# A change to a kernel

A Trainium2 kernel in Tile for eight cores. Each change is traced through the code before it is run; then its result is given, and at the end why.

## The inputs

From the reference program:

~~~python
D_MODEL = 1024
BATCH = 1
SEQ = 2048
DEPTH = 1
CHUNK = 64
D_MIX = D_MODEL
M_WIDTH = D_MIX // 2
M_HEADS = 4
M_HEAD_DIM = M_WIDTH // M_HEADS
M_CONV = 4
F_WIDTH = D_MIX // 4
F_HEADS = 4
F_HEAD_DIM = F_WIDTH // F_HEADS
Q_BLOCK = 128
C_WIDTH = D_MIX - M_WIDTH - F_WIDTH
C_GROUPS = 4
C_KERNEL = 31
RMS_EPS = 1e-6
LN_EPS = 1e-5
IN_WIDTHS = (M_WIDTH, M_WIDTH, M_WIDTH, M_WIDTH, M_WIDTH, M_HEADS, M_HEADS,
             F_WIDTH, F_WIDTH, F_WIDTH, F_WIDTH, F_HEADS,
             C_WIDTH, C_WIDTH, C_WIDTH)
D_IN = 5 * M_WIDTH + 2 * M_HEADS + 4 * F_WIDTH + F_HEADS + 3 * C_WIDTH
kernel_name = "hybrid_mlstm_fox_conformer_adaln"
_first_inputs = setup_float32
_narrow_inputs = setup_float32
~~~

The reference program's inputs, by name, type and shape, before any split over the cores:

~~~text
x: bfloat16 [1, 2048, 1024]
c: bfloat16 [1, 1024]
norm_g: bfloat16 [1, 1024]
w_ada: bfloat16 [1, 1024, 3072]
b_ada: bfloat16 [1, 3072]
w_in: bfloat16 [1, 1024, 4364]
b_in: bfloat16 [1, 4364]
m_conv_w: bfloat16 [1, 4, 1024]
m_conv_b: bfloat16 [1, 1024]
m_hn_g: bfloat16 [1, 512]
c_dw_w: bfloat16 [1, 31, 256]
c_dw_b: bfloat16 [1, 256]
c_ln_g: bfloat16 [1, 256]
c_ln_b: bfloat16 [1, 256]
w_out: bfloat16 [1, 1024, 1024]
final_g: bfloat16 [1024]
~~~

## The kernel

This version passes the check below. Parts that the changes do not touch are left out, as marked.

~~~python
import math
from concourse import mybir
import concourse.bass as bass
from concourse.libnrt import ArmIdentity
from concourse.kernels.custom_comms.operand import get_peer_info
AF = mybir.ActivationFunctionType
ALU = mybir.AluOpType
AX = mybir.AxisListType
BF = mybir.dt.bfloat16
F32 = mybir.dt.float32
NEG = -1.0e30
GROUPS = [list(range(8))]
def input_shard_spec():
    ax = ("core_a", "core_b", "hbm")
    return {"w_ada": (None, None, ax), "b_ada": (None, ax)}
def kernel(tc, ins, outs):
    nc = tc.nc
    V, S, P, T = nc.vector, nc.scalar, nc.gpsimd, nc.tensor
    pid = nc.partition_id()
    hf = pid % 2
    hd = pid // 2
    x, w_in, b_in = ins["x"][0], ins["w_in"][0], ins["b_in"]
# ... lines 23 to 29 left out
    with ExitStack() as es:
# ... lines 31 to 33 left out
        dram = es.enter_context(tc.tile_pool(name="dr", bufs=1, space=bass.MemoryType.DRAM))
        def sb(shape, dt, name, **kw):
            return pool.tile(shape, dt, name=name, **kw)
        def psA(name, dt=F32, shape=None):
            return pA.tile(shape or ([128, 512] if dt == F32 else [128, 1024]), dt, name=name, tag="A")
        def psB(name, shape=None):
            return pB.tile(shape or [128, 2, 512], F32, name=name, tag="B")
# ... lines 41 to 54 left out
        def ldx(b, j):
            nc.sync.dma_start(
                out=xs[:, b * 4 + 2 * j:b * 4 + 2 * j + 2, :],
                in_=x[ds(off[b] + j * 256, 256), :].rearrange("(j p) f -> p j f", p=128))
        def ldw(dst, c0, n, w, j):
            for i in range(j):
                with nc.allow_non_contiguous_dma(reason="weight columns"):
                    nc.sync.dma_start(out=dst[:, :, i * w:(i + 1) * w],
                                      in_=w_in.rearrange("(k p) n -> p k n", p=128)[:, :, ds(hd * w + (c0 + i * n), w)])
# ... lines 64 to 66 left out
        NB = 4364
# ... lines 68 to 87 left out
        dw2 = sb([31, 2, 64], BF, "dw2")
        def pick(dst, c0, n, w, j, row=None):
            V.tensor_copy(dst.rearrange("p (j w) -> p j w", w=w),
                          (rowt if row is None else row)[:, c0:c0 + n * j].rearrange("p (j n) -> p j n", n=n)[:, :, ds(hd * w, w)])
        def picks():
            pick(brow[:, 0:384], 1024, 512, 128, 3)
# ... lines 94 to 119 left out
        P.affine_select(out=triu[:], in_=onesF[:], compare_op=ALU.is_ge, fill=0.0, base=0,
                        pattern=[[1, 128]], channel_multiplier=-1)
# ... lines 122 to 127 left out
        P.affine_select(out=mq[:], in_=zer[:], compare_op=ALU.is_ge, fill=NEG, base=0,
                        pattern=[[-1, 128]], channel_multiplier=1)
        P.affine_select(out=mk[:], in_=zer[:], compare_op=ALU.is_ge, fill=NEG, base=0,
                        pattern=[[1, 128]], channel_multiplier=-1)
# ... lines 132 to 152 left out
        def rsqrt(dst, src, eps, w, p=128):
            P.tensor_scalar(out=dst, in0=src, scalar1=eps, scalar2=None, op0=ALU.add)
            P.tensor_tensor(dst, dst, mhalf[0:p, :].to_broadcast([p, w]), ALU.pow)
        es.enter_context(tc.manual_schedule(engines={mybir.EngineType.PE, mybir.EngineType.DVE,
# ... lines 157 to 163 left out
        cs = sb([128, 8], BF, "cs")
        V.scalar_tensor_tensor(out=cs[:], in0=cth[:], scalar=1.0, in1=C1[:, 0:8], op0=ALU.add, op1=ALU.mult)
        ss = sb([128, 9], F32, "ss")
        rr = sb([128, 9], F32, "rr")
# ... lines 168 to 174 left out
        def sumsq(i, src, n):
            if i % 2 == 0:
                S.activation(junk[0:n, :], src, AF.Square, accum_out=ss[0:n, i:i + 1])
            else:
                V.scalar_tensor_tensor(out=junk2[0:n, :], in0=src, scalar=1.0, in1=src, op0=ALU.mult, op1=ALU.mult,
                                       accum_out=ss[0:n, i:i + 1])
        def apply_r(i, src, dst, n):
            V.tensor_scalar(out=dst, in0=src, scalar1=rr[0:n, i:i + 1], scalar2=32.0, op0=ALU.mult, op1=ALU.mult)
        def tposes(b):
            for k2 in range(4):
# ... lines 185 to 190 left out
                for kk in range(2):
                    k = 2 * k2 + kk
                    if kk == 0:
                        V.tensor_scalar(out=hT[:, k, b, :], in0=tp[:, kk * 512:kk * 512 + 512], scalar1=scl[:, k:k + 1],
                                        scalar2=sft[:, k:k + 1], op0=ALU.mult, op1=ALU.add)
                    else:
                        S.activation(hT[:, k, b, :], tp[:, kk * 512:kk * 512 + 512], AF.Identity,
                                     bias=sft[:, k:k + 1], scale=scl[:, k:k + 1])
        def norm_s(b, p2):
            i0 = 4 * b + 2 * p2
            for i in (i0, i0 + 1):
                sumsq(i, xs[:, i, :], 128)
            rsqrt(rr[:, i0:i0 + 2], ss[:, i0:i0 + 2], 1024e-6, 2)
        def norm_a(b, p2):
            i0 = 4 * b + 2 * p2
            for i in (i0, i0 + 1):
                apply_r(i, xs[:, i, :], xn[:, i, :], 128)
        KR = 68
# ... lines 209 to 217 left out
        def foxproj(b):
            fp = psA("fp")
            for k in range(8):
                T.matmul(fp[:], lhsT=Wfq[:, k, :], rhs=hT[:, k, b, :], start=(k == 0), stop=(k == 7))
            gv = psA("gv")
            for r in range(4):
                o = gv[:, r * 67:r * 67 + 67]
                for k in range(8):
                    T.matmul(o, lhsT=hT[:, k, b, r * 128:r * 128 + 128], rhs=Wfg[:, k, :], start=(k == 0), stop=False)
                T.matmul(o, lhsT=onesr[:, 0:128], rhs=brow[:, 448:515], start=False, stop=True)
            return fp, gv
        def foxevac(b, fp, gv):
            gv3 = gv[:, 0:268].rearrange("p (r c) -> p r c", r=4)
            V.tensor_copy(Gl[:, 4 * b:4 * b + 4, :], gv3[:, :, 64:67])
            S.activation(KVl[b * 64:b * 64 + 64, 0:512], fp[64:128, :], AF.Identity, bias=C2[64:128, 2:3])
            V.tensor_scalar(out=Qa[0:64, b * 512:(b + 1) * 512], in0=fp[0:64, :], scalar1=C2[0:64, 2:3], scalar2=0.125,
                            op0=ALU.add, op1=ALU.mult)
            S.copy(KVl[:, 512 + b * 256:768 + b * 256].rearrange("p (r c) -> p r c", r=4), gv3[:, :, 0:64])
        mps = psA("mps")
        for j in range(3):
# ... lines 238 to 243 left out
        modl = sb([128, 3], F32, "modl")
        V.scalar_tensor_tensor(out=modl[:], in0=mps[:, 0:3], scalar=0.5, in1=C1[:, 16:19], op0=ALU.mult, op1=ALU.add)
        V.tensor_copy(Wfq[0:1, 0, 0:1], modl[0:1, 0:1])
        ldw(Wfq, 2568, 256, 64, 2)
# ... lines 248 to 268 left out
        scl = sb([128, 8], F32, "scl")
        V.scalar_tensor_tensor(out=scl[:], in0=modf[:, 8:16], scalar=1.0, in1=C1[:, 8:16], op0=ALU.add, op1=ALU.mult)
        sft = modf[:, 0:8]
        gcp = sb([128, 8], F32, "gcp")
# ... lines 273 to 285 left out
        hbm = sb([128, 2], F32, "hbm")
        V.tensor_scalar(out=hbm[:], in0=C2[:, 18:20], scalar1=0.5, scalar2=None, op0=ALU.mult)
        V.tensor_copy(C2[:, 32:63], ps[:, 32:63])
        c2 = lambda i: C2[:, i:i + 1]
        hb = sb([128, 4], F32, "hb")
        V.tensor_scalar(out=hb[:, 0:3], in0=C2[:, 7:10], scalar1=0.5, scalar2=None, op0=ALU.mult)
        V.tensor_scalar(out=hb[:, 3:4], in0=C2[:, 5:6], scalar1=0.5, scalar2=None, op0=ALU.mult)
        hb4 = sb([128, 1], F32, "hb4")
        V.tensor_scalar(out=hb4[:], in0=C2[:, 4:5], scalar1=0.5, scalar2=None, op0=ALU.mult)
        norm_s(1, 0)
        norm_s(1, 1)
# ... lines 297 to 307 left out
        for k in range(8):
            V.tensor_scalar(out=hTh[:, k, :], in0=tp[:, k * 64:k * 64 + 64], scalar1=scl[:, k:k + 1],
                            scalar2=sft[:, k:k + 1], op0=ALU.mult, op1=ALU.add)
        fpx = foxproj(1)
        foxevac(1, *fpx)
# ... lines 313 to 334 left out
        gdr = dram.tile([1, 1024], F32, name="gdr")
# ... lines 336 to 342 left out
        base = ((0, 512), (1536, 1024))
        def wol():
            V.tensor_copy(Wo[:, :, 0:1], KVa[:, :, 0:1])
            nc.sync.dma_start(out=Wo[:, 0:8:2, :], in_=w_out[0:512, :].rearrange("(h p) n -> p h n", p=128))
            nc.sync.dma_start(out=Wo[0:64, 1:8:2, :], in_=w_out[512:768, :].rearrange("(h p) n -> p h n", p=64))
            nc.sync.dma_start(out=Wo[64:128, 1:8:2, :], in_=w_out[768:1024, :].rearrange("(h p) n -> p h n", p=64))
            nc.sync.dma_start(out=fg[:], in_=ins["final_g"].rearrange("(o n) -> o n", o=1).to_broadcast([128, 1024]))
            for s in range(2):
                for h in range(2):
                    nc.sync.dma_start(out=xr[h * 64:h * 64 + 64, s, :], in_=x[ds(pid * 64 + base[s][h], 64), :])
        raws = [sb([128, 2, 544], BF, "raw%d" % i) for i in range(2)]
        qS, kS = [sb([128, 2, 512], BF, "act%d" % i) for i in range(2)]
        Vm = sb([128, 8, 129], BF, "Vm")
        P.memset(Vm[:, :, 128:129], 1.0)
        def kproj(i):
            raw = raws[i]
            for b in range(2):
                qp = psA("qp")
                for k in range(8):
                    T.matmul(qp[:], lhsT=Wqk[:, k, i * 128:i * 128 + 128], rhs=hT[:, k, b, :], start=(k == 0), stop=(k == 7))
                    if k == 3:
                        yield
                yield
                S.activation(raw[:, b, 32:544], qp[:], AF.Identity, bias=c2(i))
            hp = psA("hp")
            for k in range(8):
                T.matmul(hp[:, 0:64], lhsT=Wqk[:, k, i * 128:i * 128 + 128], rhs=hTh[:, k, :], start=(k == 0), stop=(k == 7))
            yield
            V.tensor_scalar(out=raw[:, 0, 0:32], in0=hp[:, 0:32], scalar1=c2(i), scalar2=hfc, op0=ALU.add, op1=ALU.mult)
            V.tensor_scalar(out=raw[:, 1, 0:32], in0=hp[:, 32:64], scalar1=c2(i), scalar2=None, op0=ALU.add)
        def cpg(i):
            raw, act = raws[i], (qS, kS)[i]
            for b in range(2):
                cp = psA("cp")
                for j in range(4):
                    T.matmul(cp[:], lhsT=dqk[:, 4 * i + j, :], rhs=raw[:, b, 29 + j:541 + j], start=(j == 0), stop=(j == 3))
                th = sb([128, 512], BF, "th%d%d" % (i, b), tag="th%d" % b)
                yield
                tb_ = sb([128, 512], BF, "tb%d%d" % (i, b), tag="tb%d" % b)
                S.activation(th[:], cp[:], AF.Tanh, scale=0.5, bias=hbm[:, i:i + 1])
                S.activation(tb_[:], cp[:], AF.Identity, bias=c2(18 + i))
                V.scalar_tensor_tensor(out=act[:, b, :], in0=th[:], scalar=1.0, in1=tb_[:], op0=ALU.add, op1=ALU.mult)
        gs = {}
        Sel = sb([16, 8], F32, "Sel")
        V.tensor_copy(Sel[:, 0:4], identF[0:16, ds(hf * 4, 4)])
        V.tensor_copy(Sel[:, 4:8], identF[0:16, ds(12 - hf * 4, 4)])
        SelB = sb([96, 8], BF, "SelB")
        V.memset(SelB[:], 0.0)
        for g3 in range(3):
            V.tensor_copy(SelB[32 * g3:32 * g3 + 16, :], Sel[:])
        ngS = sb([96, 128], BF, "ngS")
        V.memset(ngS[:], 0.0)
        ngr = sb([16, 128], F32, "ngr")
        ngm = sb([16, 128], BF, "ngm")
        hneg = sb([128, 2], F32, "hneg")
        V.tensor_scalar(out=hneg[:], in0=hsel[:, 0:2], scalar1=1.0, scalar2=1e30, op0=ALU.subtract, op1=ALU.mult)
        def gatesf():
            GP = sb([128, 2, 8, 3], F32, "GP")
# ... lines 401 to 404 left out
            XF = X3[:, 1:3, :].rearrange("p g c -> p (g c)")
            ga = sb([128, 32], F32, "ga")
            gb = sb([128, 32], F32, "gb")
            lf = sb([128, 32], F32, "lf")
            V.scalar_tensor_tensor(out=ga[:], in0=XF, scalar=-1.0, in1=XF, op0=ALU.mult, op1=ALU.min)
            S.preload_act_table_set("natural_log_exp_and_others")
            S.activation(gb[:], ga[:], AF.Exp)
            S.activation(gb[:], gb[:], AF.Ln, bias=1.0)
            S.preload_act_table_set("exp_and_others")
            V.scalar_tensor_tensor(out=lf[:], in0=XF, scalar=0.0, in1=gb[:], op0=ALU.min, op1=ALU.subtract)
            yield
            gps = psA("gps")
            T.matmul(gps[:, 0:32], lhsT=triu[:], rhs=lf[:], start=True, stop=True)
            T.matmul(gps[:, 32:64], lhsT=onesF[:], rhs=lf[:], start=True, stop=True)
            yield
            cin = sb([128, 2, 16], F32, "cin")
            for i in range(2):
                V.tensor_tensor_scan(cin[:, i, :], onesF[:, 0:16], gps[:, 32 + 16 * i:48 + 16 * i], 0.0, ALU.mult, ALU.add)
            cinf = cin[:].rearrange("p a b -> p (a b)")
            V.tensor_tensor(cinf, cinf, gps[:, 32:64], ALU.subtract)
            ARR = sb([128, 4, 16], F32, "ARR")
            AC = sb([128, 64], F32, "AC")
            V.memset(AC[:], 0.0)
            V.tensor_tensor(ARR[:, 1, :], cin[:, 0, :], gps[:, 0:16], ALU.add)
            V.tensor_tensor(AC[:, 32:48], cin[:, 1, :], gps[:, 16:32], ALU.add)
            V.tensor_tensor(ARR[:, 0, :], X3[:, 0, :], ARR[:, 1, :], ALU.subtract)
            V.tensor_copy(AC[:, 0:16], ARR[:, 0, :])
            yield
            aps = psA("aps")
            T.matmul(aps[0:64, 0:128], lhsT=AC[:], rhs=identF[:], start=True, stop=True)
            yield
            Lc = sb([16, 128], F32, "Lc")
            V.tensor_tensor_scan(Lc[:], onesF[0:16, :], aps[0:16, 0:128], 0.0, ALU.mult, ALU.max)
            cmD = sb([16, 16], F32, "cmD")
            V.tensor_scalar(out=cmD[:], in0=identF[0:16, 0:16], scalar1=Lc[:, 127:128], scalar2=None, op0=ALU.mult)
            ckF = sb([48, 128], F32, "ckF")
            CK = sb([48, 3, 128], BF, "CK")
            k_ = slice(32, 48)
            V.tensor_scalar(out=ckF[k_, :], in0=aps[32:48, 0:128], scalar1=-1.0, scalar2=None, op0=ALU.mult)
            V.tensor_copy(CK[k_, 0, :], ckF[k_, :])
            V.tensor_tensor(ckF[k_, :], ckF[k_, :], CK[k_, 0, :], ALU.subtract)
            V.tensor_copy(CK[k_, 1, :], ckF[k_, :])
            V.tensor_tensor(CK[k_, 2, :], ckF[k_, :], CK[k_, 1, :], ALU.subtract)
            ckd = dram.tile([3, 2048], BF, name="ckd")
            nc.sync.dma_start(out=ckd[:].rearrange("r (c t) -> c r t", c=16), in_=CK[k_, :, :])
            nc.sync.dma_start(out=K0[64:67, :], in_=ckd[:, 0:512])
            nc.sync.dma_start(out=K4[64:67, :], in_=ckd[:, ds(512 - hf * 512, 1024)])
            nc.sync.dma_start(out=Ko[64:67, 0:512], in_=ckd[:, ds(hf * 512, 512)])
            nc.sync.dma_start(out=Ko[64:67, 512:1024], in_=ckd[:, ds(1536 - hf * 512, 512)])
            yield
            T.matmul(aps[:, 128:144], lhsT=onesF[0:16, :], rhs=cmD[:], start=True, stop=True)
            yield
            GB = sb([128, 17], F32, "GB")
            V.memset(GB[:, 0:1], 0.0)
            V.tensor_tensor_scan(GB[:, 1:17], onesF[:, 0:16], aps[:, 128:144], 0.0, ALU.mult, ALU.max)
            V.tensor_tensor(cmD[:], GB[0:16, 0:16], identF[0:16, 0:16], ALU.mult)
            Pc = sb([16, 1], F32, "Pc")
            V.tensor_reduce(out=Pc[:], in_=cmD[:], op=ALU.add, axis=AX.X)
            ng = sb([16, 128], F32, "ng")
            V.tensor_scalar(out=ng[:], in0=Lc[:], scalar1=Pc[:], scalar2=-1.0, op0=ALU.max, op1=ALU.mult)
            V.tensor_copy(ngS[0:16, :], ng[:])
            V.tensor_tensor(ngr[:], ng[:], ngS[0:16, :], ALU.subtract)
            V.tensor_copy(ngm[:], ngr[:])
            V.tensor_tensor(ngS[64:80, :], ngr[:], ngm[:], ALU.subtract)
            V.tensor_copy(ngS[32:48, :], ngm[:])
            V.tensor_copy(ARR[:, 2, :], GB[:, 0:16])
            V.tensor_copy(ARR[:, 3, :], GB[:, 1:17])
            LOC = sb([128, 4, 8], F32, "LOC")
            V.tensor_copy(LOC[:, :, 0:4], ARR[:, :, ds(hf * 4, 4)])
            V.tensor_copy(LOC[:, :, 4:8], ARR[:, :, ds(12 - hf * 4, 4)])
            aL, bL, GpL, GeL = (LOC[:, i, :] for i in range(4))
            yield
            ngB = psB("ngB")
            for j in range(8):
                T.matmul(ngB[:, j // 4, (j % 4) * 128:(j % 4) * 128 + 128], lhsT=SelB[:, j:j + 1].to_broadcast([96, 128]),
                         rhs=ngS[:], start=True, stop=True)
            T.matmul(aps[:, 144:152], lhsT=ng[:], rhs=Sel[:], start=True, stop=True)
            ngM = psB("ngM")
            for j in range(8):
                src = ngM[:, j // 4, (j % 4) * 128:(j % 4) * 128 + 128]
                T.matmul(src, lhsT=SelB[:, j:j + 1].to_broadcast([96, 128]), rhs=ngS[:], start=True, stop=False)
                T.matmul(src, lhsT=ident[:], rhs=mk[:], start=False, stop=True)
            yield
            EX = sb([128, 40], F32, "EX")
            EXo = sb([128, 40], F32, "EXo")
            V.tensor_tensor(EX[:, 0:8], aps[:, 144:152], bL, ALU.subtract)
            V.tensor_scalar(out=EX[:, 0:8], in0=EX[:, 0:8], scalar1=80.0, scalar2=None, op0=ALU.min)
            V.tensor_tensor(EX[:, 8:16], aL, GeL, ALU.subtract)
            V.tensor_scalar(out=EX[:, 8:16], in0=EX[:, 8:16], scalar1=lnc[:], scalar2=None, op0=ALU.add)
            V.tensor_tensor(EX[:, 16:24], GpL, GeL, ALU.subtract)
            for b in range(2):
                V.tensor_scalar(out=EX[:, 24 + 4 * b:28 + 4 * b], in0=GpL[:, 4 * b:4 * b + 4], scalar1=GpL[:, 4 * b:4 * b + 1],
                                scalar2=-1.0, op0=ALU.subtract, op1=ALU.mult)
            V.tensor_scalar(out=EX[:, 32:35], in0=GB[:, 4:13:4], scalar1=GpL[:, 4:5], scalar2=0.0,
                            op0=ALU.subtract, op1=ALU.min)
            S.activation(EXo[:, 0:35], EX[:, 0:35], AF.Exp)
            V.tensor_tensor(EXo[:, 34:35], EXo[:, 34:35], nhf, ALU.mult)
# ... lines 502 to 504 left out
            aLc = sb([128, 8], F32, "aLc")
            V.tensor_scalar(out=aLc[:], in0=aL, scalar1=lnc[:], scalar2=None, op0=ALU.add)
            for j in range(8):
                src = ngB[:, j // 4, (j % 4) * 128:(j % 4) * 128 + 128]
                S.activation(Et[:, j, :], src, AF.Exp, bias=GpL[:, j:j + 1])
            for j in range(8):
                src = ngM[:, j // 4, (j % 4) * 128:(j % 4) * 128 + 128]
                S.activation(Dm[:, j, :], src, AF.Exp, bias=aLc[:, j:j + 1])
            gs.update(em=em, ws=ws, dec=dec, kap=kap, cco=cco, Dm=Dm, Et=Et)
        Kw = sb([128, 8, 128], BF, "Kw")
# ... lines 515 to 517 left out
        def statesf():
# ... lines 519 to 522 left out
                    T.transpose(kt[:, j * 128:j * 128 + 128], kS[:, b, j * 128:j * 128 + 128], ident[:])
                kts.append(kt)
            for b in range(2):
                for j in range(4):
                    c = 4 * b + j
                    if True:
                        S.activation(Kw[:, c, :], kts[b][:, j * 128:j * 128 + 128], AF.Identity, scale=gs['ws'][:, c:c + 1])
            yield
            for b in range(2):
                wp = psB("wp")
                for j in range(4):
                    T.matmul(wp[:, j // 2, (j % 2) * 129:(j % 2) * 129 + 129], lhsT=Kw[:, 4 * b + j, :], rhs=Vm[:, 4 * b + j, :],
                             start=True, stop=True)
                S.copy(Wst[:, 4 * b:4 * b + 4, :].rearrange("p (a c) d -> p a (c d)", a=2), wp[:, :, 0:258])
            yield
            for j in range(1, 4):
                for b in range(2):
                    prev = Wst[:, 4 * b, :] if j == 1 else Cl[:, 4 * b + j, :]
                    dst = Cl[:, 4 * b + j + 1, :] if j < 3 else Ul[:, b, :]
                    V.scalar_tensor_tensor(out=dst, in0=prev, scalar=gs['dec'][:, 4 * b + j:4 * b + j + 1],
                                           in1=Wst[:, 4 * b + j, :], op0=ALU.mult, op1=ALU.add)
        Ua = sb([128, 8, 258], BF, "Ua", tag="rB")
        def uag():
            with tc.collective(replica_groups=GROUPS, shared_outs=[Ua[:]], sems=1) as cc:
                (recv,) = cc.sems
                inc = cc.remote_dma_broadcast_einops(Ua[:], Ul[:].rearrange("p a b -> p (a b)"), remote_sem=recv,
                                                     repeat="R p f -> S p R f")
                cc.wait_inc(recv, inc, acquire=[Ua[:]])
        V0 = sb([128, 4, 65], BF, "V0")
        V4 = sb([128, 8, 65], BF, "V4")
        Vo = sb([128, 8, 65], BF, "Vo")
        for t in (V0, V4, Vo):
            P.memset(t[:, :, 64:65], 1.0)
        def prep():
            flat = KVa[:].rearrange("p r f -> p (r f)")
            P.tensor_copy(K0[0:64, :], flat[0:64, ds(hd * 2048, 512)])
            P.tensor_copy(K4[0:64, 0:512], flat[0:64, ds(hd * 2048 + 1024 - hf * 1024, 512)])
            P.tensor_scalar(out=K4[0:64, 512:1024], in0=flat[64:128, ds(hd * 2048 + 1024, 512)], scalar1=nhf[64:128, :],
                            scalar2=None, op0=ALU.mult)
            V.scalar_tensor_tensor(out=K4[0:64, 512:1024], in0=flat[0:64, ds(hd * 2048 + 1024, 512)], scalar=hfc[0:64, :],
                                   in1=K4[0:64, 512:1024], op0=ALU.mult, op1=ALU.add)
            P.tensor_copy(Vo[:, :, 0:64], KVl[:, 512:1024].rearrange("p (c d) -> p c d", c=8))
            P.tensor_copy(V0[:, :, 0:64], flat[:, ds(hd * 2048 + 512, 256)].rearrange("p (c d) -> p c d", c=4))
            P.tensor_copy(V4[:, 0:4, 0:64], flat[:, ds(hd * 2048 + 1024 - hf * 1024 + 512, 256)].rearrange("p (c d) -> p c d", c=4))
            P.tensor_copy(V4[:, 4:8, 0:64], flat[:, ds(hd * 2048 + 1792 - hf * 256, 256)].rearrange("p (c d) -> p c d", c=4))
        def pass1():
            mx = sb([128, 3, 4], F32, "mx")
            mcol = sb([128, 2, 4], F32, "mcol")
            mx2 = sb([128, 4, 2], F32, "mx2")
            for i in range(4):
                qi = slice(i * 128, i * 128 + 128)
                n = (i + 1) * 128
                mp1 = psB("mp1", [128, 1024])
                T.matmul(mp1[:, 0:512], lhsT=Qx[0:67, qi], rhs=K0[0:67, :], start=True, stop=True)
                T.matmul(mp1[:, 512:512 + n], lhsT=Qa[0:67, qi], rhs=Ko[0:67, 0:n], start=True, stop=False)
                T.matmul(mp1[:, 512 + n - 128:512 + n], lhsT=ident[:], rhs=mq[:], start=False, stop=True)
                yield
                V.reduce_max(mx[:, 0, i:i + 1], mp1[:, 0:512], axis=AX.X)
                V.reduce_max(mx[:, 1, i:i + 1], mp1[:, 512:512 + n], axis=AX.X)
            for i in range(4):
                qi = slice(512 + i * 128, 512 + i * 128 + 128)
                n = (i + 1) * 128
                mp1 = psB("mp1", [128, 1024])
                for j in range(2):
                    T.matmul(mp1[:, j * 512:j * 512 + 512], lhsT=Qa[0:67, qi], rhs=K4[0:67, j * 512:j * 512 + 512], start=True, stop=True)
                mp2 = psA("mp2")
                T.matmul(mp2[:, 0:n], lhsT=Qa[0:67, qi], rhs=Ko[0:67, 512:512 + n], start=True, stop=False)
                T.matmul(mp2[:, n - 128:n], lhsT=ident[:], rhs=mq[:], start=False, stop=True)
                yield
                V.reduce_max(mx2[:, i, 0:1], mp1[:], axis=AX.X)
                V.reduce_max(mx2[:, i, 1:2], mp2[:, 0:n], axis=AX.X)
            V.tensor_reduce(out=mx[:, 2, :], in_=mx2[:], op=ALU.max, axis=AX.X)
            for b in range(2):
                V.scalar_tensor_tensor(out=mcol[:, b, :], in0=mx[:, 0, :], scalar=hneg[:, b:b + 1], in1=mx[:, 1 + b, :],
                                       op0=ALU.add, op1=ALU.max)
            mh = sb([128, 8], BF, "mh")
            V.tensor_scalar(out=mh[:], in0=mcol[:].rearrange("p a b -> p (a b)"), scalar1=-1.0, scalar2=None, op0=ALU.mult)
            yield
            mt = psA("mt", BF)
            T.transpose(mt[0:8, 0:128], mh[:], ident[:])
            mts = sb([8, 128], BF, "mts")
            V.tensor_copy(mts[:], mt[0:8, 0:128])
            mdr = dram.tile([1, 1024], BF, name="mdr")
            nc.sync.dma_start(out=mdr[:].rearrange("r (c t) -> (r c) t", t=128), in_=mts[:])
            nc.sync.dma_start(out=Qa[67:68, :], in_=mdr[:])
            nc.sync.dma_start(out=Qx[67:68, :], in_=mdr[:, ds(512 - hf * 512, 512)])
        def wof():
            for k in range(8):
                P.tensor_tensor(Wo[:, k, :], Wo[:, k, :], gB[:], ALU.mult)
                yield
        def cproj(i, halo):
            cp = psA("ccp")
            for k in range(8):
                for b in range(2):
                    T.matmul(cp[b * 64:b * 64 + 64, 0:512], lhsT=Wc[:, k, i * 64:i * 64 + 64], rhs=hT[:, k, b, :],
                             start=(k == 0), stop=(k == 7))
                if k == 3:
                    yield
            hp = None
            if halo:
                hp = psA("chp")
                for k in range(8):
                    for b in range(2):
                        T.matmul(hp[b * 64:b * 64 + 64, 0:32], lhsT=Wc[:, k, i * 64:i * 64 + 64],
                                 rhs=hTh[:, k, b * 32:b * 32 + 32], start=(k == 0), stop=(k == 7))
            return cp, hp
        czs = sb([128, 512], BF, "czs")
        def czf():
            zp, _ = yield from cproj(2, False)
            yield
            thz = sb([128, 512], BF, "thz")
            zb = sb([128, 512], BF, "zb")
            S.activation(thz[:], zp[:], AF.Tanh, scale=0.5, bias=hb[:, 3:4])
            S.activation(zb[:], zp[:], AF.Identity, bias=c2(5))
            V.scalar_tensor_tensor(out=czs[:], in0=thz[:], scalar=1.0, in1=zb[:], op0=ALU.add, op1=ALU.mult)
        def convf():
            sg = sb([128, 544], BF, "sg")
            u = sb([128, 544], BF, "u")
            gp, gh = yield from cproj(1, True)
            yield
            S.activation(sg[:, 32:544], gp[:], AF.Tanh, scale=0.5, bias=hb4[:])
            S.activation(sg[:, 0:32], gh[:, 0:32], AF.Tanh, scale=0.5, bias=hb4[:])
            ap_, ah = yield from cproj(0, True)
            yield
            V.tensor_scalar(out=sg[:], in0=sg[:], scalar1=1.0, scalar2=0.5, op0=ALU.add, op1=ALU.mult)
            V.scalar_tensor_tensor(out=u[:, 0:32], in0=ah[:, 0:32], scalar=c2(3), in1=sg[:, 0:32], op0=ALU.add, op1=ALU.mult)
            V.tensor_scalar(out=u[:, 0:32], in0=u[:, 0:32], scalar1=hmc, scalar2=None, op0=ALU.mult)
            V.scalar_tensor_tensor(out=u[:, 32:544], in0=ap_[:], scalar=c2(3), in1=sg[:, 32:544], op0=ALU.add, op1=ALU.mult)
            u2 = [sb([128, 544], BF, "u2%d" % b) for b in range(2)]
            for b in range(2):
                V.memset(u2[b][64:128, 543:544], 0.0)
                P.tensor_copy(u2[b][0:64, :], u[64 * b:64 * b + 64, :])
                P.tensor_copy(u2[b][64:128, 0:543], u[64 * b:64 * b + 64, 1:544])
            yield
            vp = psA("vp")
            for p in range(16):
                for b in range(2):
                    T.matmul(vp[b * 64:b * 64 + 64, :], lhsT=dcv[:, p, :], rhs=u2[b][:, 2 + 2 * p:514 + 2 * p],
                             start=(p == 0), stop=(p == 15))
                if p % 8 == 7:
                    yield
            uc = sb([128, 512], BF, "uc")
            S.activation(uc[:], vp[:], AF.Identity, bias=c2(6))
            yield
            ut = psA("ut", BF)
            for j in range(4):
                T.transpose(ut[:, j * 128:j * 128 + 128], uc[:, j * 128:j * 128 + 128], ident[:])
            cst = sb([128, 8, 6], F32, "cst")
            cmv = sb([128, 8, 2], F32, "cmv")
            crs = sb([128, 8], F32, "crs")
            xv = sb([128, 512], BF, "xv")
            for j in range(8):
                V.bn_stats(cst[:, j, :], ut[:, j * 64:j * 64 + 64])
            for j in range(8):
# ... lines 677 to 686 left out
            th2 = sb([128, 512], BF, "th2")
            S.activation(th2[:], vt[:, 0:512], AF.Tanh, bias=hb[:, 1:2], scale=hb[:, 0:1])
            sv = sb([128, 512], BF, "sv")
            V.tensor_scalar(out=sv[:], in0=vt[:, 0:512], scalar1=c2(7), scalar2=c2(8), op0=ALU.mult, op1=ALU.add)
            yield
            V.scalar_tensor_tensor(out=sv[:], in0=th2[:], scalar=1.0, in1=sv[:], op0=ALU.add, op1=ALU.mult)
            for b in range(2):
                h_ = slice(b * 64, b * 64 + 64)
                V.scalar_tensor_tensor(out=ysend[b][64:128, :, 1, :], in0=sv[h_, :].rearrange("p (s t) -> p s t", s=8),
                                       scalar=0.25, in1=czs[h_, :].rearrange("p (s t) -> p s t", s=8),
                                       op0=ALU.mult, op1=ALU.mult)
        tho = sb([128, 8, 320], BF, "tho")
        zz = sb([128, 8, 192], BF, "zz")
        zs, fzs = zz[:, :, 0:128], zz[:, :, 128:192]
        def vrows():
            for b in range(2):
                rp = psA("rv")
                for r in range(4):
                    o = rp[:, r * 128:r * 128 + 128]
                    for k in range(8):
                        T.matmul(o, lhsT=hT[:, k, b, r * 128:r * 128 + 128], rhs=Wr[:, k, 0:128], start=(k == 0), stop=False)
                    T.matmul(o, lhsT=onesr[:, 0:128], rhs=brow[:, 0:128], start=False, stop=True)
                    if r == 1:
                        yield
                yield
                S.copy(Vm[:, 4 * b:4 * b + 4, 0:128], rp[:].rearrange("p (r d) -> p r d", r=4))
        def ozrows():
            for rt in range(8):
                b, c0 = rt // 4, (rt % 4) * 128
                rp = psA("rp")
                for k in range(8):
                    T.matmul(rp[:, 0:320], lhsT=hT[:, k, b, c0:c0 + 128], rhs=Wr[:, k, 128:448], start=(k == 0), stop=False)
                T.matmul(rp[:, 0:320], lhsT=onesr[:, 0:128], rhs=brow[:, 128:448], start=False, stop=True)
                yield
                S.activation(tho[:, rt, :], rp[:, 0:320], AF.Tanh, scale=0.5)
                V.scalar_tensor_tensor(out=zz[:, rt, :], in0=tho[:, rt, 128:320], scalar=1.0, in1=rp[:, 128:320],
                                       op0=ALU.add, op1=ALU.mult)
                if rt % 4 == 3:
                    V.tensor_scalar(out=tho[:, rt - 3:rt + 1, 0:128], in0=tho[:, rt - 3:rt + 1, 0:128], scalar1=1.0,
                                    scalar2=None, op0=ALU.add)
        Cb = sb([128, 8, 129], BF, "Cb")
        qs = sb([128, 2, 512], BF, "qs", tag="jk")
        Pm = sb([128, 8, 128], BF, "Pm", tag="jm")
        den = sb([128, 8, 1], F32, "den")
        ho = sb([128, 8, 128], F32, "ho", tag="rA")
        st = sb([128, 8, 6], F32, "st")
        mv = sb([128, 8, 2], F32, "mv")
        rst = sb([128, 8], F32, "rst")
        nmr = sb([128, 8], F32, "nmr")
        ym = sb([128, 8, 128], BF, "ym")
        car = sb([128, 2, 129], F32, "car")
        def cbf(b):
            for j in range(4):
                c = 4 * b + j
                if j == 0:
                    V.tensor_copy(Cb[:, c, :], car[:, b, :])
                else:
                    loc = Wst[:, c - 1, :] if j == 1 else Cl[:, c, :]
                    V.scalar_tensor_tensor(out=Cb[:, c, :], in0=car[:, b, :], scalar=gs['kap'][:, c:c + 1], in1=loc,
                                           op0=ALU.mult, op1=ALU.add)
        def carf():
            UA, UB = Ua[:, ds(hd * 2, 1), :], Ua[:, ds(hd * 2 + 1, 1), :]
# ... lines 749 to 751 left out
            U = [Up[:, 0, 0:129], Up[:, 1, 0:129], Up[:, 1, 129:258]]
            V.tensor_scalar(out=car[:, 0, :], in0=U[0], scalar1=hfc, scalar2=None, op0=ALU.mult)
            V.tensor_scalar(out=car[:, 1, :], in0=U[0], scalar1=gs['cco'][:, 0:1], scalar2=None, op0=ALU.mult)
            for i in range(1, 3):
                V.scalar_tensor_tensor(out=car[:, 1, :], in0=U[i], scalar=gs['cco'][:, i:i + 1], in1=car[:, 1, :],
                                       op0=ALU.mult, op1=ALU.add)
            cbf(0)
            cbf(1)
        def qsf():
            P.tensor_tensor(qs[:].rearrange("p a b -> p (a b)"), qS[:].rearrange("p a b -> p (a b)"),
                            gs['Et'][:].rearrange("p a b -> p (a b)"), ALU.mult)
        def mlstm(b):
# ... lines 764 to 771 left out
            for j in range(4):
                c = 4 * b + j
                o = np_[:, j // 2, (j % 2) * 129:(j % 2) * 129 + 129]
                T.matmul(o, lhsT=Pm[:, c, :], rhs=Vm[:, c, :], start=True, stop=False)
                T.matmul(o, lhsT=qs[:, b, j * 128:j * 128 + 128], rhs=Cb[:, c, :], start=False, stop=True)
            yield
            dsl = den[:, 4 * b:4 * b + 4, 0]
# ... lines 779 to 782 left out
            V.tensor_tensor(dsl, dd[:], gs['em'][:, 4 * b:4 * b + 4], ALU.max)
            V.tensor_scalar(out=dsl, in0=dsl, scalar1=2.0, scalar2=None, op0=ALU.mult)
            V.reciprocal(dsl, dsl)
            for j in range(4):
# ... lines 787 to 799 left out
            for j in range(4):
                c = 4 * b + j
                S.activation(ho[:, c, :], ho[:, c, :], AF.Identity, bias=nmr[:, c:c + 1], scale=rst[:, c:c + 1])
            V.tensor_tensor(ym[:, 4 * b:4 * b + 4, :], ho[:, 4 * b:4 * b + 4, :], zs[:, 4 * b:4 * b + 4, :], ALU.mult)
            yield
            yt = psA("yt", BF)
            for j in range(4):
                T.transpose(yt[:, j * 128:j * 128 + 128], ym[:, 4 * b + j, :], ident[:])
            S.activation(ysend[b][:, :, 0, :], yt[:, 0:512].rearrange("p (s t) -> p s t", s=8), AF.Identity,
                         scale=hb[:, 2:3])
        PTa = sb([128, 8, 512], BF, "PTa", tag="t1")
        PTb = sb([128, 12, 512], BF, "PTb", tag="xn")
        def diag(PT, b, t0, j2):
            e = psB("ed")
            for jj in range(2):
                j = 2 * j2 + jj
                q0 = b * 512 + j * 128
                n = 512 - j * 128
                T.matmul(e[:, jj, 0:n], lhsT=Ko[:, q0:q0 + 128], rhs=Qa[:, q0:q0 + n], start=True, stop=False)
                T.matmul(e[:, jj, 0:128], lhsT=ident[:], rhs=mk[:], start=False, stop=True)
            for jj in range(2):
                j = 2 * j2 + jj
                n = 512 - j * 128
                S.activation(PT[:, t0 + j, j * 128:512], e[:, jj, 0:n], AF.Exp)
        def full(PT, K, Q, t0, j2):
            e = psB("ef")
            for jj in range(2):
                j = 2 * j2 + jj
                T.matmul(e[:, jj, :], lhsT=K[:, j * 128:j * 128 + 128], rhs=Q, start=True, stop=True)
            S.activation(PT[:, t0 + 2 * j2:t0 + 2 * j2 + 2, :].rearrange("p a b -> p (a b)"),
                         e[:].rearrange("p a b -> p (a b)"), AF.Exp)
        OX = sb([128, 260], F32, "OX")
# ... lines 832 to 867 left out
        def finish(b, op):
            O = sb([128, 4, 65], F32, "O%d" % b)
            V.scalar_tensor_tensor(out=O[:].rearrange("p a b -> p (a b)"), in0=OX[:], scalar=hsel[:, b:b + 1],
                                   in1=op[:, 0:260], op0=ALU.mult, op1=ALU.add)
            rl = sb([128, 4, 1], F32, "rl%d" % b)
            V.tensor_scalar(out=rl[:], in0=O[:, :, 64:65], scalar1=2.0, scalar2=None, op0=ALU.mult)
            V.reciprocal(rl[:], rl[:])
            yf = sb([128, 4, 64], BF, "yf%d" % b)
# ... lines 876 to 883 left out
        def stage(b):
# ... lines 885 to 904 left out
            rsqrt(zss[:, 1:2], zss[:, 0:1], 1024e-6, 1)
            V.tensor_scalar(out=zss[:, 1:2], in0=zss[:, 1:2], scalar1=32.0, scalar2=None, op0=ALU.mult)
            ol = sb([128, 1024], BF, "ol%d" % b)
            V.scalar_tensor_tensor(out=ol[:], in0=zf, scalar=zss[:, 1:2], in1=fg[:], op0=ALU.mult, op1=ALU.mult)
            oa = sb([128, 8, 1024], BF, "oa%d" % b, tag=("hT", "xn")[b])
            with tc.collective(replica_groups=GROUPS, shared_outs=[oa[:]], sems=1, stream="out%d" % b) as cc:
                (recv,) = cc.sems
                for arm in tc.SwitchCoreId([mybir.EngineType.Pool, mybir.EngineType.SP], n=128):
                    r = arm.logical % 8
                    root = phys[arm.logical - r]
                    if r == 0:
# ... lines 916 to 919 left out
                        for h in range(2):
                            nc.sync.dma_start(out=out[base[b][h]:base[b][h] + 64, :], in_=ol[h * 64:h * 64 + 64, :])
                            nc.sync.dma_start(
                                out=out[base[b][h] + 64:base[b][h] + 512, :].rearrange("(s p) n -> p s n", p=64),
                                in_=oa[h * 64:h * 64 + 64, 1:8, :])
                    else:
                        to = get_peer_info(arm.pa, root)
                        cc.remote_dma(oa[:, r, :], ol[:], remote_sem=recv, pid=to.peer_pid,
                                      routing_id=to.peer_routing_id, dma_engine_mask=to.peer_dma_mask)
        phys = {a.logical: a.pa for a in (ArmIdentity(k, n=128) for k in range(128))}
        ET = mybir.EngineType
        G, ST, P1, CV, F0, F1, M0, M1 = gatesf(), statesf(), pass1(), convf(), fox0(), fox1(), mlstm(0), mlstm(1)
        Z0, Z1 = stage(0), stage(1)
        def run(seq):
            for t in seq.split():
                g = gens[t.rstrip("*")]
                if callable(g):
                    g()
                elif t.endswith("*"):
                    for _ in g:
                        pass
                else:
                    next(g, None)
        gens = dict(K=kproj(1), Q=kproj(0), k=cpg(1), q=cpg(0), V=vrows(), O=ozrows(), z=czf(),
                    G=G, ST=ST, P=P1, C=CV, F0=F0, F1=F1, M0=M0, M1=M1, Z0=Z0, Z1=Z1, prep=prep, qs=qsf,
                    uag=uag, W=wof(), wol=wol, car=carf)
        run("K K K K G C G G C K C G G C K Q G G Q Q prep G G C wol")
        run("Q P P V P V k P k V V P V k* ST P P ST P ST ST* Q P* Q q q q* W W W C uag qs C W W W z z")
        run("F0 z C O F0 C O car F0 M0 O F0 O C F0 O M0 F0 C F0 M0 C F1 M1 F0* F1 O W W C F1 O M0 M1 F1 O* M1 F1 M0* C*")
        run("Z0 F1 M1 F1 M1 Z0 F1 M1* F1* Z1 Z0* Z1*")
~~~

## The check

Each version is built for the chip and then run in the instruction-level simulator with its race detector on. The run must end, and the outputs must be finite and agree with the reference within bounds. A version can fail by a data race, a semaphore race, a deadlock, NaN or inf, wrong values, a read of memory that it has not written, or a refusal by the build. The simulator fills memory that was never written with NaN and refuses most reads of bytes that still belong to an earlier tile. Tile gives a tile its slot at its first write; tiles of one tag take their slots in the order in which the code first writes them, while other ready work may be reordered; a deadlock over slots is found when the kernel is built.

## Change 1, to the kernel above

~~~diff
--- before.py
+++ after.py
@@ -362,26 +362,32 @@
                     T.matmul(qp[:], lhsT=Wqk[:, k, i * 128:i * 128 + 128], rhs=hT[:, k, b, :], start=(k == 0), stop=(k == 7))
                     if k == 3:
                         yield
-                yield
-                S.activation(raw[:, b, 32:544], qp[:], AF.Identity, bias=c2(i))
+                if i == 1 and b == 0:
+                    S.activation(raw[:, b, 32:544], qp[:], AF.Identity, bias=c2(i))
+                else:
+                    V.tensor_scalar(out=raw[:, b, 32:544], in0=qp[:], scalar1=c2(i), scalar2=None, op0=ALU.add)
+                yield
             hp = psA("hp")
             for k in range(8):
                 T.matmul(hp[:, 0:64], lhsT=Wqk[:, k, i * 128:i * 128 + 128], rhs=hTh[:, k, :], start=(k == 0), stop=(k == 7))
-            yield
             V.tensor_scalar(out=raw[:, 0, 0:32], in0=hp[:, 0:32], scalar1=c2(i), scalar2=hfc, op0=ALU.add, op1=ALU.mult)
             V.tensor_scalar(out=raw[:, 1, 0:32], in0=hp[:, 32:64], scalar1=c2(i), scalar2=None, op0=ALU.add)
         def cpg(i):
             raw, act = raws[i], (qS, kS)[i]
+            tt = []
             for b in range(2):
                 cp = psA("cp")
                 for j in range(4):
                     T.matmul(cp[:], lhsT=dqk[:, 4 * i + j, :], rhs=raw[:, b, 29 + j:541 + j], start=(j == 0), stop=(j == 3))
                 th = sb([128, 512], BF, "th%d%d" % (i, b), tag="th%d" % b)
-                yield
                 tb_ = sb([128, 512], BF, "tb%d%d" % (i, b), tag="tb%d" % b)
                 S.activation(th[:], cp[:], AF.Tanh, scale=0.5, bias=hbm[:, i:i + 1])
                 S.activation(tb_[:], cp[:], AF.Identity, bias=c2(18 + i))
-                V.scalar_tensor_tensor(out=act[:, b, :], in0=th[:], scalar=1.0, in1=tb_[:], op0=ALU.add, op1=ALU.mult)
+                tt.append((th, tb_))
+                yield
+            for b in range(2):
+                V.scalar_tensor_tensor(out=act[:, b, :], in0=tt[b][0][:], scalar=1.0, in1=tt[b][1][:], op0=ALU.add,
+                                       op1=ALU.mult)
         gs = {}
         Sel = sb([16, 8], F32, "Sel")
         V.tensor_copy(Sel[:, 0:4], identF[0:16, ds(hf * 4, 4)])
@@ -416,7 +422,6 @@
             gps = psA("gps")
             T.matmul(gps[:, 0:32], lhsT=triu[:], rhs=lf[:], start=True, stop=True)
             T.matmul(gps[:, 32:64], lhsT=onesF[:], rhs=lf[:], start=True, stop=True)
-            yield
             cin = sb([128, 2, 16], F32, "cin")
             for i in range(2):
                 V.tensor_tensor_scan(cin[:, i, :], onesF[:, 0:16], gps[:, 32 + 16 * i:48 + 16 * i], 0.0, ALU.mult, ALU.add)
@@ -432,7 +437,6 @@
             yield
             aps = psA("aps")
             T.matmul(aps[0:64, 0:128], lhsT=AC[:], rhs=identF[:], start=True, stop=True)
-            yield
             Lc = sb([16, 128], F32, "Lc")
             V.tensor_tensor_scan(Lc[:], onesF[0:16, :], aps[0:16, 0:128], 0.0, ALU.mult, ALU.max)
             cmD = sb([16, 16], F32, "cmD")
@@ -453,7 +457,6 @@
             nc.sync.dma_start(out=Ko[64:67, 512:1024], in_=ckd[:, ds(1536 - hf * 512, 512)])
             yield
             T.matmul(aps[:, 128:144], lhsT=onesF[0:16, :], rhs=cmD[:], start=True, stop=True)
-            yield
             GB = sb([128, 17], F32, "GB")
             V.memset(GB[:, 0:1], 0.0)
             V.tensor_tensor_scan(GB[:, 1:17], onesF[:, 0:16], aps[:, 128:144], 0.0, ALU.mult, ALU.max)
@@ -484,7 +487,6 @@
                 src = ngM[:, j // 4, (j % 4) * 128:(j % 4) * 128 + 128]
                 T.matmul(src, lhsT=SelB[:, j:j + 1].to_broadcast([96, 128]), rhs=ngS[:], start=True, stop=False)
                 T.matmul(src, lhsT=ident[:], rhs=mk[:], start=False, stop=True)
-            yield
             EX = sb([128, 40], F32, "EX")
             EXo = sb([128, 40], F32, "EXo")
             V.tensor_tensor(EX[:, 0:8], aps[:, 144:152], bL, ALU.subtract)
@@ -534,7 +536,8 @@
                     T.matmul(wp[:, j // 2, (j % 2) * 129:(j % 2) * 129 + 129], lhsT=Kw[:, 4 * b + j, :], rhs=Vm[:, 4 * b + j, :],
                              start=True, stop=True)
                 S.copy(Wst[:, 4 * b:4 * b + 4, :].rearrange("p (a c) d -> p a (c d)", a=2), wp[:, :, 0:258])
-            yield
+            if True:
+                yield
             for j in range(1, 4):
                 for b in range(2):
                     prev = Wst[:, 4 * b, :] if j == 1 else Cl[:, 4 * b + j, :]
@@ -576,9 +579,9 @@
                 T.matmul(mp1[:, 0:512], lhsT=Qx[0:67, qi], rhs=K0[0:67, :], start=True, stop=True)
                 T.matmul(mp1[:, 512:512 + n], lhsT=Qa[0:67, qi], rhs=Ko[0:67, 0:n], start=True, stop=False)
                 T.matmul(mp1[:, 512 + n - 128:512 + n], lhsT=ident[:], rhs=mq[:], start=False, stop=True)
-                yield
                 V.reduce_max(mx[:, 0, i:i + 1], mp1[:, 0:512], axis=AX.X)
                 V.reduce_max(mx[:, 1, i:i + 1], mp1[:, 512:512 + n], axis=AX.X)
+                yield
             for i in range(4):
                 qi = slice(512 + i * 128, 512 + i * 128 + 128)
                 n = (i + 1) * 128
@@ -588,9 +591,10 @@
                 mp2 = psA("mp2")
                 T.matmul(mp2[:, 0:n], lhsT=Qa[0:67, qi], rhs=Ko[0:67, 512:512 + n], start=True, stop=False)
                 T.matmul(mp2[:, n - 128:n], lhsT=ident[:], rhs=mq[:], start=False, stop=True)
-                yield
                 V.reduce_max(mx2[:, i, 0:1], mp1[:], axis=AX.X)
                 V.reduce_max(mx2[:, i, 1:2], mp2[:, 0:n], axis=AX.X)
+                if i < 3:
+                    yield
             V.tensor_reduce(out=mx[:, 2, :], in_=mx2[:], op=ALU.max, axis=AX.X)
             for b in range(2):
                 V.scalar_tensor_tensor(out=mcol[:, b, :], in0=mx[:, 0, :], scalar=hneg[:, b:b + 1], in1=mx[:, 1 + b, :],
@@ -629,7 +633,6 @@
         czs = sb([128, 512], BF, "czs")
         def czf():
             zp, _ = yield from cproj(2, False)
-            yield
             thz = sb([128, 512], BF, "thz")
             zb = sb([128, 512], BF, "zb")
             S.activation(thz[:], zp[:], AF.Tanh, scale=0.5, bias=hb[:, 3:4])
@@ -639,9 +642,9 @@
             sg = sb([128, 544], BF, "sg")
             u = sb([128, 544], BF, "u")
             gp, gh = yield from cproj(1, True)
-            yield
             S.activation(sg[:, 32:544], gp[:], AF.Tanh, scale=0.5, bias=hb4[:])
             S.activation(sg[:, 0:32], gh[:, 0:32], AF.Tanh, scale=0.5, bias=hb4[:])
+            yield
             ap_, ah = yield from cproj(0, True)
             yield
             V.tensor_scalar(out=sg[:], in0=sg[:], scalar1=1.0, scalar2=0.5, op0=ALU.add, op1=ALU.mult)
@@ -659,7 +662,7 @@
                 for b in range(2):
                     T.matmul(vp[b * 64:b * 64 + 64, :], lhsT=dcv[:, p, :], rhs=u2[b][:, 2 + 2 * p:514 + 2 * p],
                              start=(p == 0), stop=(p == 15))
-                if p % 8 == 7:
+                if p == 7:
                     yield
             uc = sb([128, 512], BF, "uc")
             S.activation(uc[:], vp[:], AF.Identity, bias=c2(6))
@@ -708,8 +711,8 @@
                     T.matmul(o, lhsT=onesr[:, 0:128], rhs=brow[:, 0:128], start=False, stop=True)
                     if r == 1:
                         yield
-                yield
                 S.copy(Vm[:, 4 * b:4 * b + 4, 0:128], rp[:].rearrange("p (r d) -> p r d", r=4))
+                yield
         def ozrows():
             for rt in range(8):
                 b, c0 = rt // 4, (rt % 4) * 128
@@ -717,13 +720,13 @@
                 for k in range(8):
                     T.matmul(rp[:, 0:320], lhsT=hT[:, k, b, c0:c0 + 128], rhs=Wr[:, k, 128:448], start=(k == 0), stop=False)
                 T.matmul(rp[:, 0:320], lhsT=onesr[:, 0:128], rhs=brow[:, 128:448], start=False, stop=True)
-                yield
                 S.activation(tho[:, rt, :], rp[:, 0:320], AF.Tanh, scale=0.5)
                 V.scalar_tensor_tensor(out=zz[:, rt, :], in0=tho[:, rt, 128:320], scalar=1.0, in1=rp[:, 128:320],
                                        op0=ALU.add, op1=ALU.mult)
                 if rt % 4 == 3:
                     V.tensor_scalar(out=tho[:, rt - 3:rt + 1, 0:128], in0=tho[:, rt - 3:rt + 1, 0:128], scalar1=1.0,
                                     scalar2=None, op0=ALU.add)
+                yield
         Cb = sb([128, 8, 129], BF, "Cb")
         qs = sb([128, 2, 512], BF, "qs", tag="jk")
         Pm = sb([128, 8, 128], BF, "Pm", tag="jm")
@@ -943,7 +946,7 @@
         gens = dict(K=kproj(1), Q=kproj(0), k=cpg(1), q=cpg(0), V=vrows(), O=ozrows(), z=czf(),
                     G=G, ST=ST, P=P1, C=CV, F0=F0, F1=F1, M0=M0, M1=M1, Z0=Z0, Z1=Z1, prep=prep, qs=qsf,
                     uag=uag, W=wof(), wol=wol, car=carf)
-        run("K K K K G C G G C K C G G C K Q G G Q Q prep G G C wol")
-        run("Q P P V P V k P k V V P V k* ST P P ST P ST ST* Q P* Q q q q* W W W C uag qs C W W W z z")
-        run("F0 z C O F0 C O car F0 M0 O F0 O C F0 O M0 F0 C F0 M0 C F1 M1 F0* F1 O W W C F1 O M0 M1 F1 O* M1 F1 M0* C*")
-        run("Z0 F1 M1 F1 M1 Z0 F1 M1* F1* Z1 Z0* Z1*")
+        run("K K G K K K C G C k G k prep G C C Q k* G Q C Q")
+        run("V V wol P Q Q* P V V P q P q P ST P ST P P* q* P* M0 M1 C ST* uag qs W W W C z z* W W W car")
+        run("F0 F0 O F0 F0 O C O F0 O F0 C M0 O M0 F1 F1 O C F1 M0 F1 O C* F1 M0* F1 F0* O* Z0")
+        run("W W F1 M1 Z0 M1 F1* M1* Z1 Z0* Z1*")
~~~

### Trace

1. The diff, in order.
- `kproj`: the evacuation of `qp` precedes its yield. It goes to `V.tensor_scalar` except for `i == 1 and b == 0`. The yield after `hp` goes.
- `cpg`: `th` and `tb_` of both `b` are written first; both `act` products come in a last segment.
- `gatesf`: four yields go (`gps`, `aps`, the 128:144 matmul, `ngM`).
- `statesf`: `if True: yield`, no effect.
- `pass1`, `czf`, `convf`, `vrows`, `ozrows`: PSUM readers move ahead of yields, or yields go.
- `run` strings: new interleaving, with M0 and M1 called once before `qs` and `car`, one Z0 before the last two W, and `wol` later.

2. Are the trip counts enough?
- `kproj` now has four yields, so five segments. K appears 2 + 3 = 5 times before the first k. Q appears three times in the first string, then `Q Q*`, before the first q.
- `cpg` has three segments: `k k k*` and `q q q*`. Both finish before ST and `qs` respectively.
- `gatesf` had eight printed yields, nine segments, and nine G calls. Since ST needs `gs['ws']`, the old kernel finished it in nine, so the missing lines add no yield. Now four yields and five segments meet five G calls, all before ST.
- `vrows` does its work in four segments, and V appears four times before ST. `wof` needs eight calls: 3 + 3 + 2.
- P has nine segments; two starred tokens drain it before F0. This closes by count.

3. Does the new evacuation fit its engine? `V.tensor_scalar(out=raw[:, b, 32:544], in0=qp[:], ...)` reads one fp32 PSUM tensor of 512 columns and writes bf16 in SBUF; `c2(i)` is a [128,1] column. The Trainium skill allows VectorE one PSUM tensor input. Adding the bias and casting matches the Identity activation. The halo columns 0:32 are written in K's fifth segment, before `cpg` reads 29 + j onward. Closed.

4. Can `cpg` overwrite its held pairs? For i = 1, `th10` and `th11` use tags th0 and th1, as `tb10` and `tb11` use tb0 and tb1. They are distinct, so holding both across a yield needs one slot each. For i = 0, the first write of th0 comes at the first q, after k*, where `act` has consumed the older pair. Even one slot per tag has its release earlier in code order. The values are `(th + 1) * tb_` per b as before. No cycle.

5. PSUM slots: how many exist? In the old order, at the fourth C, `hp` (not yet evacuated), `aps`, `ap_` and `ah` are live together: four A slots. Old `gatesf` held `ngB` and `ngM` across a yield: two B slots of two banks. Four plus four is the eight banks per partition, so A is four and B is two.

6. New first string, run by hand.
- K1 writes `qp`, K2 evacuates; K3 and K4 repeat it; K5 opens and closes `hp`.
- C1 holds `gp`; G2 opens and closes `gps`; C2 adds `gh` and reads both.
- G3 opens `aps`, held to G5. The second k uses one more slot and closes it.
- C3 opens `ap_`, C4 adds `ah`, Q1 opens `qp`: `aps`, `ap_`, `ah`, `qp` are four, exactly full.
- k* opens no PSUM tile. G5 writes only existing `aps` and two B tiles, and reads them all. Q2 evacuates `qp`; C5 reads `ap_` and `ah`; Q3 opens the next `qp`.
No fifth slot is asked for, so this string closes at the limit.

7. New second string. V1 holds `rp` beside Q3's `qp`, two slots; V2 releases one and Q4 the other. `pass1` now reads `mp1` and `mp2` before each yield, so each trip returns them: i = 0 reads 128 columns of the diagonal part, i = 3 reads 512. The last trip has no yield and runs on to `mx2`, already written for all four rows. ST starts after `kS`, `Vm` and `gs` exist. The printed part of `statesf` copies each `wp` at once.

8. Do M0 and M1 before `qs` and `car` read unwritten `qs` or `Cb`? `T.matmul(o, lhsT=qs[...], rhs=Cb[...])` reads both. Whether the first segment ends before that line is decided in the left-out head of `mlstm`, as is any PSUM tile that the first call leaves open. Inputs in scope at that call are ready: `qS` by q*, `kS` by k*, `Dm` by G5. The second M0 call comes after `car`, where `cbf` writes all of `Cb`. The open part is a risk, not a finding.

9. Third string: are the gate rows ready? `ozrows` writes rt 0 to 3, then adds 1 to `tho` in rt 3, before its fourth yield. Four O calls precede the second M0. O* completes rt 7 before M1's second call. The fox finishing segments are partly left out; F0* lies after O4 and F1* after O*. C6 opens `vp`, C7 finishes it and reads it into `uc`; its two halves lie in different quadrants. `z z*` finishes `czs` before the last C segment reads it.

10. Final stage. M0*, C* and F0* all precede the first Z0, so the printed producers of `ysend[0]` are complete. Does Z0 read `Wo` before k = 6 and 7 are scaled? Its first segment is left out; the two W calls precede the second Z0. `wol` itself still precedes every W, so the loads of `Wo` are ahead of its scaling. `oa` for b = 0 reuses the hT tag; all printed readers of `hT` end by O*, and Z0* follows. For b = 1 the xn tag follows F1*.

11. Do the earlier reads race on PSUM? Removing a yield does not remove a dependency: `gps`, `aps`, `qp` and `rp` are still written by matmuls and read by later instructions on the same tile, and the framework makes the wait on the producing engine. The added reads sit outside any critical section. The new 128:144 matmul position only clears bits in `aps`, not data, by the Trainium skill's PSUM page, and its group is a single matmul. Closed.

12. Weighing. No printed line fails. The tightest printed place is Q1 with all four A slots live, closed by Q2's evacuation and by G5 needing no new A tile. The riskiest new access is the early M0/M1, whose input `Dm` is closed by `S.activation(Dm[:, j, :], src, AF.Exp, bias=aLc[:, j:j + 1])` in G5. Its left-out head and the early Z0 keep some doubt. The forecast is a pass.

Verdict before the run: it passes the check (chance of passing: 69 in 100).

### Result

The version passed the check.

## Why change 1 passed

A near version read memory that it had not written, or went out of bounds:

~~~text
concourse.bass_interp.WorkerFailure: Worker process crashed during simulation: 1 (exit code 1), 2 (exit code 1), 3 (exit code 1), 4 (exit code 1), 5 (exit code 1), 6 (exit code 1), 7 (exit code 1), 8 (exit code 1)
Worker 1 raised RuntimeError: Attempt to read data for sbuf tensor czs_623 (id: 94) accessed memory that's uninitialized
(The other workers' errors are in this exception's `raised`, and on stderr.)
~~~

From that version to this one:

~~~diff
--- before.py
+++ after.py
@@ -948,5 +948,5 @@
                     uag=uag, W=wof(), wol=wol, car=carf)
         run("K K G K K K C G C k G k prep G C C Q k* G Q C Q")
-        run("V V wol P Q Q* P V V P q P q P ST P ST P P* q* P* M0 M1 C ST* uag qs W W W C W W W car")
+        run("V V wol P Q Q* P V V P q P q P ST P ST P P* q* P* M0 M1 C ST* uag qs W W W C z z* W W W car")
         run("F0 F0 O F0 F0 O C O F0 O F0 C M0 O M0 F1 F1 O C F1 M0 F1 O C* F1 M0* F1 F0* O* Z0")
-        run("W W F1 z z* M1 Z0 M1 F1* M1* Z1 Z0* Z1*")
+        run("W W F1 M1 Z0 M1 F1* M1* Z1 Z0* Z1*")
~~~

The place that the near version shows to break is the token order that places `czf` against the end of `convf`. `czf` is the sole printed writer of `czs`; the last segment of `convf` reads it in `in1=czs[h_, :]`. These are generators, so code order is the order of tokens in the `run` strings, and a read can depend only on a write issued before it.

After the change `czf` has one yield, in `cproj`, so `z z*` completes it. That pair stands in the second string, after the seventh C. The seventh C ends just after `uc` is written. At least one more printed yield, after `sv`, lies between it and the `czs` read, and the eighth C is in the third string. Every read of `czs` therefore follows its write.

The near version had `z z*` in the last string, after the third string's `C*`. Its `convf` finished first, and the message follows: `czs_623` "accessed memory that's uninitialized". The two strings are all that differ, which ties the message to the order. In the passing kernel the third `z` came before the first C of the third string, which gave the same protection. The rule comes from the code order and the message.

On a chip. No chip run of this version is shown, and a pass in the simulator leaves that open.

The trace in hindsight. The forecast was right. Step 9 decided it: "`z z*` finishes `czs` before the last C segment reads it". Step 12 named the early M0/M1 as riskiest instead; the near run shows the `czs` order was a real edge.

Step 11 is false in "only clears bits in `aps`": that matmul also writes columns 128:144.

Steps 8 and 10 rested on left-out heads of `mlstm` and `stage`; the pass settles both for the simulator. Step 5's slot counts were inferred, the pool lines being left out.

To carry over. When a change reorders generator tokens, count each generator's yields and check that the token finishing a tile's writer stands before the token that runs its reader, since a later write cannot serve an earlier read.
